# A change to a kernel

A Trainium2 kernel in raw Bass. Each change is traced through the code before it is run; then its result is given, and at the end why.

## The inputs

From the reference program:

~~~python
D_MODEL = 1024
BATCH = 1
SEQ = 256
DEPTH = 1
NSA_HEADS = 8
NSA_KV_GROUPS = 2
NSA_HPG = NSA_HEADS // NSA_KV_GROUPS
NSA_HEAD_DIM = 64
CMP_BLOCK = 32
CMP_STRIDE = 16
CMP_HIDDEN = 256
SLC_BLOCK = 64
SLC_COUNT = 16
WINDOW = 512
Q_BLOCK = 128
ROPE_THETA = 500000.0
ROPE_DIM = NSA_HEAD_DIM // 4
RET_HEADS = 4
RET_HEAD_DIM = 128
RET_CHUNK = 128
RET_ROT_BASE = 10000.0
MLP_HIDDEN = 4 * D_MODEL
NORM_EPS = 1e-6
NEG = -1e30
BIG = 1e30
NSA_Q_W = NSA_HEADS * NSA_HEAD_DIM
NSA_KV_W = NSA_KV_GROUPS * NSA_HEAD_DIM
RET_W = RET_HEADS * RET_HEAD_DIM
IN_SIZES = (NSA_Q_W, NSA_KV_W, NSA_KV_W, NSA_KV_W, NSA_KV_W, NSA_KV_W, NSA_KV_W, 3 * NSA_HEADS,
            RET_W, RET_W, RET_W, RET_W, D_MODEL, D_MODEL)
IN_WIDTH = sum(IN_SIZES)
MEM_LEN = 256
EPS = 1e-6
CHUNK = 64
SSD_D_INNER = D_MODEL
SSD_HEAD_DIM = 64
SSD_HEADS = SSD_D_INNER // SSD_HEAD_DIM
SSD_GROUPS = 2
SSD_STATE = 128
SSD_CONV = 4
SSD_CONV_CH = SSD_D_INNER + 2 * SSD_GROUPS * SSD_STATE
DT_MIN = 1e-3
def setup_inputs(seed=0):
    out = dict(first_inputs(seed))
    for name, value in second_inputs(seed + 1).items():
        if name != "x":
            out[name + "_2"] = value
    return out
def setup_inputs(seed=0):
    import zlib
    import numpy as np
    out = dict(_drawn_inputs(seed))
    spreads = {}
    factors = {'norm_mix': 2.808,
     'cmp_pos_k': 8.0,
     'cmp_pos_v': 2.811,
     'norm_mix_2': 2.838,
     'ssd_conv_b_2': 4.543,
     'ssd_norm_2': 5.445,
     'gla_b_a_2': 8.0,
     'gla_norm_2': 8.0,
     'norm_xattn_2': 8.0,
     'norm_mem_2': 8.0,
     'norm_ffn_2': 12.1,
     'norm_final_2': 8.011,
     'ssd_D_2': 8.0}
    for name, (base, spread) in spreads.items():
        noise = np.random.default_rng([zlib.crc32(name.encode()), seed]).standard_normal(out[name].shape)
        drawn = base * np.exp(spread * noise) if base else spread * noise
        out[name] = __import__('jax').numpy.asarray(drawn.astype(out[name].dtype))
    for name, factor in factors.items():
        out[name] = (out[name] * factor).astype(out[name].dtype)
    return out
~~~

## The kernel

This version passes the check below. Parts that the changes do not touch are left out, as marked.

~~~python
import math
from collections import deque, namedtuple
from contextlib import ExitStack
import numpy as np
import concourse.bass as bass
import concourse.mybir as mybir
F32 = mybir.dt.float32
F32R = mybir.dt.float32r
I32 = mybir.dt.int32
ALU = mybir.AluOpType
ACT = mybir.ActivationFunctionType
AX = mybir.AxisListType
P = 128
D = 1024
# ... lines 15 to 19 left out
ROOM = 28102
NEVER = 1 << 30
CONSTS = dict(upper=128, after=128, causal=128, cmask=30, crow=2, inv=72, keep=256, strips=30, own=8, decay=1024)
COLS = dict(norm_mix=8, norm_mlp=8, norm_mix_2=8, ssd_norm_2=8, gla_norm_2=2, norm_xattn_2=8, norm_mem_2=8,
            norm_ffn_2=8, conv_w=48, conv_b=12, gla_b=4, pe_k=16, pe_v=16)
ROWS = dict(norm_final=1024, norm_final_2=1024, ssd_dt_bias_2=16, ssd_A_log_2=16, ssd_D_2=16)
MIX, MLP, MIX2, MEM, XATTN, FFN = range(6)
SEMS = (
    "x0", "x1", "ident", "consts", "decay", "cols", "rows", "pos", "w1k", "w1v", "w2k", "w2v", "wa2", "mem", "out",
    "pe", "hi", "lo",
    "act_step", "dve_step", "pool_step",
# ... lines 31 to 37 stand in the diff
)
Group = namedtuple("Group", "bank at use")
class Tile:
    def __init__(self, i, srcs, k, n, raw, h, l, load):
        self.i, self.srcs, self.k, self.n = i, srcs, k, n
        self.raw, self.h, self.l = raw, h, l
        self.slot, self.load = i % RAW, load
        self.release = None
def offsets(sizes):
    at, out = 0, {}
# ... lines 48 to 51 left out
def bc(v, axis, shape):
    return v.unsqueeze(axis).to_broadcast(shape)
def halves(v):
    return v.rearrange("p (s n) -> p s n", s=2)
def chunks(v, n):
    return v.rearrange("p (c n) -> p c n", c=n)
class Room:
    def __init__(self, tensor, at):
        self.tensor, self.at = tensor, at
# ... lines 61 to 64 left out
def build(nc, a, out):
    with ExitStack() as ctx:
# ... lines 67 to 73 left out
        ident_, junk, half, ssq = sbuf("ident", [P, P]), sbuf("junk", [P, D]), sbuf("half", [P, 16]), sbuf("ssq", [P, 256])
        rows_rstd = sbuf("rows_rstd", [P, 256])
        final_col = sbuf("final_col", [P, 16])
        ident = ident_[:, :]
        with nc.sbuf_tensor("room", [P, ROOM], F32) as room:
            pass
        room_r = sbuf("room_r", [P, ROOM], F32R)
        psum = ctx.enter_context(nc.psum_tensor("ps", [P, 8, 512], F32))
        s = {n: ctx.enter_context(nc.semaphore("s_" + n)) for n in SEMS}
        landed = [ctx.enter_context(nc.semaphore(f"s_landed{i}")) for i in range(RAW)]
        taken = [ctx.enter_context(nc.semaphore(f"s_taken{b}")) for b in range(8)]
# ... lines 85 to 88 left out
        const, col, row = table(consts, CONSTS), table(cols, COLS), table(rows, ROWS)
        early = offsets(CONSTS)[0]["decay"][0]
        upper, after = const("upper"), const("after")
        def f32(at, n):
            return room[:, at:at + n]
# ... lines 94 to 122 left out
        half_of = lambda g: slice(64 * g, 64 * g + 64)
# ... lines 124 to 151 left out
        nsaT, retT = pair(4096, 4), pair(6144, 4)
        w1v = f32(4096, 4096).rearrange("p (j n) -> p j n", j=16)
        rqT, rkT = (chunks(r1.take(1024), 4) for _ in range(2))
        RS = chunks(rqk_all[:, 0:1536], 4)
        decay = chunks(const("decay"), 4)
        rss, rrs = stat(8), stat(8)
        ups = [pair(4096 + 1024 * i, 2) for i in range(4)]
        tmps = [chunks(f32(8192 + 512 * i, 512), 2) for i in range(4)]
        r2 = Room(room, 8192)
        craw = chunks(r2.take(3108), 12)
# ... lines 162 to 171 stand in the diff
        gq = chunks(r2.take(1024), 4)
        gk_all = r2.take(1024)
        gk = chunks(gk_all, 4)
        gv = r2.take(2048).rearrange("p (t n) -> p t n", t=2)
        a1T = r2.take(256)
        xs_all = r2.take(2048)
        at_sig = r2.at - 1024
        xs = xs_all.rearrange("p (t n) -> p t n", t=2)
        X = r2.take(2048).rearrange("p (t n) -> p t n", t=2)
# ... lines 181 to 189 stand in the diff
        gr = f32(12288, 2048).rearrange("p (t n) -> p t n", t=2)
        la, bcum = (chunks(zs_all[:, i:i + 1024], 4) for i in (0, 1024))
        kt_ = la
        kh = chunks(xs_all[:, 0:1024], 4)
        sig2 = chunks(f32(at_sig, 4096), 16)
        ST = [chunks(v, 4) for v in (gk_all[:, 0:512], gk_all[:, 512:1024], CB_all[:, 0:512])]
        ke, qe = (chunks(r2.take(512), 4) for _ in range(2))
        dec = r2.take(16)
        dec3 = dec.rearrange("p (h c) -> p h c", c=4)
        tmpg = chunks(big[:, 0, :], 4)
# ... lines 200 to 213 left out
        where = {}
# ... lines 215 to 217 left out
        def tensor(e):
            count, uses, fifo, seen = 0, [0] * 8, deque(range(8)), {}
            def need(sem, n):
                if seen.get(id(sem), 0) < n:
                    seen[id(sem)] = n
                    e.wait_ge(sem, n)
            def out_of(*names):
                for name in names:
                    need(taken[where[name].bank], where[name].use)
            def bank():
                b = fifo.popleft()
                uses[b] += 1
                if uses[b] > 1:
                    need(taken[b], uses[b] - 1)
                return b
# ... lines 233 to 240 left out
            def done(inst):
                nonlocal count
                count += 1
                inst.then_inc(s["pe"], 1)
                return count
            def ends(inst, name, b):
                where[name] = Group(b, done(inst), uses[b])
                fifo.append(b)
# ... lines 249 to 261 left out
            def group(ps, pairs):
                for i, (l, r) in enumerate(pairs):
                    last = e.matmul(ps, l, r, start=i == 0, stop=i == len(pairs) - 1)
                return last
# ... lines 266 to 332 left out
            def step(n=1):
                for _ in range(n):
                    next(fill, None)
# ... lines 336 to 456 left out
            C = psum[:, b, 0:240].rearrange("p (t i n) -> p t i n", t=2, i=4)
# ... lines 458 to 591 left out
            def last_outputs(last_tiles, own, n):
                need(s["upT"], 16 + n)
                last_own = bank()
                for t, c, ps in ((0, slice(0, 512), psum[:, own[2], :]), (1, slice(0, 256), psum[:, own[3], 0:256]),
                                 (1, slice(256, 512), psum[:, last_own, 0:256])):
                    tok, alone = slice(t * P, t * P + P), c.start == 256
# ... lines 598 to 604 left out
                    if alone:
                        ends(last, "last", last_own)
                    else:
                        ends(last, (("down", 1), 1, t), own[2 + t])
# ... lines 609 to 620 left out
            def conv():
                next(convs)
                next(convs)
            fill = chain(tm("z", w2, 0, 1024, xT, x_ready(MIX2)), fm("gq", w2, 2576, 512, xT, x_ready(MIX2)),
                         fm("gk", w2, 3088, 512, xT, x_ready(MIX2)), tm("gv", w2, 3600, 1024, xT, x_ready(MIX2)),
                         tm("r", w2, 4624, 1024, xT, x_ready(MIX2)), fm("sig2", w2, 5664, 2048, xT, x_ready(MIX2)),
                         fm(("first", 1), a["w_up_ssd_2"][0], 0, D, yT, lambda k: need(s["yT"], 4)))
            step()
            conv()
# ... lines 630 to 634 left out
            for t in range(2):
                last = e.transpose(psum[:, b, 16 * t:16 * t + 16], a1T[32:48, t * P:t * P + P], ident[32:48, 32:48])
            ends(last, "dt", b)
            conv()
            step(2)
            conv()
            step(2)
            conv()
            step(2)
            for t in range(2):
                for q in range(2):
                    need(s["silu"], 2 * q + 2)
                    turn(("xs", t, q), [cv[:, 4 * q + j, t * P:t * P + P] for j in range(4)])
# ... lines 648 to 704 stand in the diff
            need(s["wa2"], 16)
            for i in range(2):
                b = bank()
                for c in range(2):
                    h = 2 * i + c
                    last = group(psum[:, b, 256 * c:256 * c + 256], [(wa2[:, h * P:h * P + P], a1T[0:16, :])])
                ends(last, ("la", i), b)
            step(8)
            need(s["qt"], 1)
            need(s["kt"], 1)
            need(s["kh"], 1)
            for t in range(2):
                b = bank()
                c0, c1 = 2 * t * 64, 2 * t * 64 + 64
                for h in range(4):
                    o = psum[:, b, h * P:h * P + P]
                    group(o[0:64, 0:64], [(kt_[:, h, c0:c1], gq[:, h, c0:c1])])
                    group(o[0:64, 64:P], [(kh[:, h, c0:c1], gq[:, h, c1:c1 + 64])])
                    last = group(o[64:P, :], [(kt_[:, h, c1:c1 + 64], gq[:, h, c0:c1 + 64])])
                ends(last, ("ST", t), b)
# ... lines 725 to 727 left out
            for h in range(4):
                last = group(psum[:, b, h * P:h * P + P], [(ke[:, h, :], qe[:, h, :])])
            ends(last, "ST2", b)
# ... lines 731 to 736 left out
            for j in range(4):
                t, i = divmod(j, 2)
                b = bank()
                for c in range(2):
# ... lines 741 to 744 left out
                    last = group(psum[:, b, 256 * c:256 * c + 256], pairs)
                ends(last, ("o", j), b)
# ... lines 747 to 804 left out
        def scalar(e):
            hi, steps, behind, behind_at = 0, 0, iter(()), NEVER
            def step(inst):
                nonlocal steps
                steps += 1
                inst.then_inc(s["act_step"], 1)
            def settle():
                e.wait_ge(s["act_step"], steps)
            def round_tile():
# ... lines 814 to 818 left out
                e.activation(t.h, t.raw, ACT.Copy).then_inc(s["hi"], 1)
                hi += 1
            def until(v):
                nonlocal behind_at
                while True:
                    tile_at = gives_back(hi) if hi < len(tiles) else NEVER
                    if min(tile_at, behind_at) >= v:
                        return
                    if behind_at <= tile_at:
                        behind_at = next(behind, NEVER)
                    else:
                        round_tile()
# ... lines 831 to 835 left out
            def full(name):
                until(where[name].at)
                e.wait_ge(s["pe"], where[name].at)
            def emptied(inst, name):
                inst.then_inc(taken[where[name].bank], 1)
            def out_of(name):
                e.wait_ge(taken[where[name].bank], where[name].use)
# ... lines 843 to 846 left out
            def sum_of(v, t, q, u):
# ... lines 848 to 852 left out
                e.activation(junk[:, h:h + 512], v[:, t, 512 * q:512 * q + 512], ACT.Square, accum_out=sums[sq_of[u]][t][q],
                             scale=1 / 32).then_inc(s["sumsq"], 1)
            def rounds(u, q, eager=False):
                for t in range(2):
# ... lines 857 to 860 left out
                    e.activation(dst_of[u][0][:, 4 * q:4 * q + 4, t * P:t * P + P],
                                 chunks(big[:, t, 512 * q:512 * q + 512], 4), ACT.Copy).then_inc(s["xT_hi"], 1)
            def mixed(u, sig):
                for q in range(4):
                    full((("second", u), q))
                    e.wait_ge(s["mix"], 4 * u + q + 1)
                    e.activation(mixT[u][0][:, 2 * q:2 * q + 2, :], sig[:, 8 + 2 * q:10 + 2 * q, :], ACT.Copy).then_inc(s["mix_hi"], 1)
# ... lines 868 to 922 left out
            def tm_out(dst, name, blocks, u, f=ACT.Copy):
                for blk in range(blocks):
                    for t in range(2):
# ... lines 926 to 928 left out
                        e.activation(dst[:, t, 512 * blk:512 * blk + 512], psum[:, g.bank, :], f,
                                     scale=scaled(u, t)).then_inc(taken[g.bank], 1)
# ... lines 931 to 956 left out
            for c in range(2):
                inst = e.activation(hid[1][:, c, :].rearrange("p (g i n) -> p g i n", g=2, i=4),
# ... lines 959 to 965 left out
            for g in range(2):
                r, c = half_of(g), slice(15 * g, 15 * g + 15)
                inst = e.activation(kTc[r, c], psum[r, where["kTc"].bank, c], ACT.Copy)
# ... lines 969 to 975 left out
            e.activation(pc2, pc2, ACT.Exp).then_inc(s["pc_exp"], 1)
            def scores(p):
# ... lines 978 to 983 left out
                for g in range(2):
                    S = halves(psum[:, where["S", p, g].bank, 0:2 * nk])
                    for br in range(2):
                        n = 2 * g + br
                        inst = e.activation(probs_of(p)[:, g, br, :], S[:, br, :], ACT.Exp, bias=nmax[:, p, n:n + 1],
                                            scale=0.125, accum_out=psums[:, p, n:n + 1])
# ... lines 990 to 1005 left out
            for p in range(8):
# ... lines 1007 to 1011 left out
                if p in (4, 6):
                    t = (p - 4) // 2
                    full(("RO", t))
                    for h in range(4):
                        e.activation(junk[:, 512 * t + h * P:512 * t + h * P + P], psum[:, where["RO", t].bank, h * P:h * P + P], ACT.Square,
                                     accum_out=rss[:, 4 * t + h:4 * t + h + 1]).then_inc(s["ret_sq"], 1)
                if p in (5, 7):
                    t = (p - 5) // 2
                    full(("retT", t))
                    e.activation(retT[0][:, :, t * P:t * P + P], chunks(psum[:, where["retT", t].bank, :], 4),
                                 ACT.Copy).then_inc(s["retT_hi"], 1)
                if p % 4 == 3:
                    t = p // 4
                    full(("O", t))
                    e.activation(nsaT[0][:, :, t * P:t * P + P], chunks(psum[:, where["O", t].bank, :], 4),
                                 ACT.Copy).then_inc(s["oT_hi"], 1)
# ... lines 1028 to 1033 left out
            def up(q):
                full(("up", q))
                r = tmps[q % 4]
                e.activation(r, halves(psum[:, where["up", q].bank, :]), ACT.Relu).then_inc(s["up"], 1)
                if q >= 4:
                    until(where["down", 0, q - 4].at)
                    e.wait_ge(s["pe"], where["down", 0, q - 4].at)
                out_of(("up", q))
                e.activation(ups[q % 4][0], r, ACT.Copy).then_inc(s["up_hi"], 1)
# ... lines 1043 to 1045 left out
            for q in range(2):
                for t in range(2):
                    e.wait_ge(s["z"], 2 * q + t + 1)
                    c = slice(512 * q, 512 * q + 512)
                    e.activation(big[:, t, c], z[:, t, c], ACT.Square, accum_out=zsums[t][q], scale=1 / 32).then_inc(s["zsq"], 1)
            def silu(q):
                e.wait_ge(s["conv"], 2 * q + 2)
                v = cv[:, 2 * q:2 * q + 2, :]
                e.activation(v, v, ACT.Silu).then_inc(s["silu"], 1)
            def conv_in(q):
                full(("cv", q))
                out_of(("cv", q))
                for i in (2 * q, 2 * q + 1):
                    e.activation(cv[:, i, :], craw[:, i, 0:256], ACT.Identity, scale=cw[:, i, 0:1],
                                 bias=col("conv_b")[:, i:i + 1]).then_inc(s["conv_in"], 1)
# ... lines 1061 to 1064 left out
            until(where["spread", MIX2].at)
            put_behind(projections2())
            e.wait_ge(s["pad"], 1)
            conv_in(0)
            conv_in(1)
            until(where["a1dt"].at + 1)
            for t in range(2):
                e.wait_ge(s["zrstd"], t + 1)
                e.activation(x[:, t, :], z[:, t, :], ACT.Copy, scale=rstd[sq_of[MIX2]][t]).then_inc(s["y"], 1)
            conv_in(2)
            e.wait_ge(s["rows"], 80)
            e.activation(Aexp, row("ssd_A_log_2"), ACT.Exp).then_inc(s["Aexp"], 1)
            full("dt")
            e.wait_ge(s["soft_e"], 1)
            e.activation(e_, e_, ACT.Exp).then_inc(s["soft_exp"], 1)
            conv_in(3)
            until(where["cv", 3].at + 3)
            silu(0)
            silu(1)
            conv_in(4)
            silu(2)
            conv_in(5)
            for q in range(3, 6):
                silu(q)
            for t in range(2):
# ... lines 1090 to 1123 stand in the diff
            e.wait_ge(s["la_min"], 1)
            step(e.activation(tmpg, tmpg, ACT.Exp))
            settle()
            e.activation(tmpg, tmpg, ACT.Ln, bias=1.0).then_inc(s["la_ln"], 1)
            until(where["la", 1].at + 4)
            e.wait_ge(s["bcum"], 4)
            e.activation(tmpg, bcum, ACT.Exp, scale=1 / 16).then_inc(s["bexp"], 1)
            e.activation(kt_, bcum, ACT.Exp, scale=-1 / 16).then_inc(s["bexp"], 1)
            until(where["la", 1].at + 5)
            e.wait_ge(s["klast"], 1)
            e.activation(kh, kh, ACT.Exp, scale=1 / 16).then_inc(s["khexp"], 1)
            e.activation(dec.unsqueeze(2), bcum.rearrange("p h (c n) -> p (h c) n", c=4)[:, :, 63:64], ACT.Exp,
                         scale=1 / 16).then_inc(s["dec"], 1)
            until(max(where["r", 1, 1].at + 1, where["la", 1].at + 6))
# ... lines 1138 to 1143 left out
            def o_T(j):
# ... lines 1145 to 1147 left out
                e.activation(oT[0][:, c0:c0 + 4, t * P:t * P + P], chunks(gr[:, t, 512 * (j % 2):512 * (j % 2) + 512], 4),
                             ACT.Copy).then_inc(s["oT2_hi"], 1)
            for j in range(4):
                full(("o", j))
                for c in range(2):
                    e.activation(junk[:, 512 * (j % 2) + 256 * c:512 * (j % 2) + 256 * c + 256], psum[:, where["o", j].bank, 256 * c:256 * c + 256], ACT.Square,
                                 accum_out=gss[:, 2 * j + c:2 * j + c + 1]).then_inc(s["o_sum"], 1)
# ... lines 1155 to 1159 left out
            until(where["sig2", 7].at + 3)
# ... lines 1161 to 1168 left out
            for h in range(4):
                full(("xS", h))
                e.wait_ge(s["px_max"], h + 1)
                for t in range(2):
                    inst = e.activation(px[:, t, h, :], psum[:, where["xS", h].bank, 256 * t:256 * t + 256], ACT.Exp,
                                        bias=xm[:, 2 * h + t:2 * h + t + 1], scale=x_scale[:, t:t + 1],
                                        accum_out=xden[:, 2 * h + t:2 * h + t + 1])
                    if t == 0:
                        step(inst)
# ... lines 1178 to 1183 left out
            for h in range(4):
# ... lines 1185 to 1187 left out
                e.activation(oxT[0][:, 2 * h:2 * h + 2, :], halves(psum[:, where["ox", h].bank, :]),
                             ACT.Copy).then_inc(s["ox_hi"], 1)
            residual("xo", FFN)
            until(where["spread", FFN].at)
            for q in range(11):
                full(("gate", q))
                out_of(("gate", q))
                e.activation(tmps[q % 4], tmps[q % 4], ACT.Silu).then_inc(s["gated"], 1)
# ... lines 1196 to 1199 left out
                e.activation(ups[q % 4][0], tmps[q % 4], ACT.Copy).then_inc(s["up_hi"], 1)
# ... lines 1201 to 1208 left out
            e.activation(junk[:, 512:768], x[:, 1, 512:768], ACT.Square, accum_out=sums[sq_of["final"]][1][1],
                         scale=1 / 32).then_inc(s["sumsq"], 1)
            e.wait_ge(s["rstd"], 2 * nth_rstd["final"] + 1)
            e.wait_ge(s["last_row"], 2)
            e.activation(x[:, 0, 0:512], big[:, 0, 0:512], ACT.Copy, scale=rstd[sq_of["final"]][0]).then_inc(s["out_act"], 1)
# ... lines 1214 to 1218 left out
            e.activation(junk[:, 768:D], x[:, 1, 768:D], ACT.Square, accum_out=sum_D, scale=1 / 32).then_inc(s["sumsq"], 1)
            e.wait_ge(s["rstd"], 2 * nth_rstd["final"] + 2)
            e.activation(x[:, 1, 0:512], big[:, 1, 0:512], ACT.Copy, scale=rstd[sq_of["final"]][1]).then_inc(s["out_act"], 1)
# ... lines 1222 to 1225 left out
        def vector(e):
            lo, steps, behind, behind_at = 0, 0, iter(()), NEVER
            def step(inst):
                nonlocal steps
                steps += 1
                inst.then_inc(s["dve_step"], 1)
            def settle():
                e.wait_ge(s["dve_step"], steps)
            def rest_of_tile():
# ... lines 1235 to 1237 left out
                e.tensor_tensor(t.l, t.raw, t.h.bitcast(F32), ALU.subtract).then_inc(s["lo"], 1)
                lo += 1
            def until(v):
                nonlocal behind_at
                while True:
                    tile_at = gives_back(lo) if lo < len(tiles) else NEVER
                    if min(tile_at, behind_at) >= v:
                        return
                    if behind_at <= tile_at:
                        behind_at = next(behind, NEVER)
                    else:
                        rest_of_tile()
# ... lines 1250 to 1254 left out
            def full(name):
                until(where[name].at)
                e.wait_ge(s["pe"], where[name].at)
            def emptied(inst, name):
                inst.then_inc(taken[where[name].bank], 1)
            def out_of(name):
                e.wait_ge(taken[where[name].bank], where[name].use)
            def bank_of(name):
                return psum[:, where[name].bank, :]
            def tt(o, i0, i1, op):
                return e.tensor_tensor(o, i0, i1, op)
            def ts(o, i, s1, op0, s2=None, op1=None):
                return e.tensor_scalar(o, i, s1, s2, op0) if op1 is None else e.tensor_scalar(o, i, s1, s2, op0, op1)
            def stt(o, i, sc, i1, op0, op1):
                return e.scalar_tensor_tensor(out=o, in0=i, scalar=sc, in1=i1, op0=op0, op1=op1)
            def rest(src, dst, hi_sem, n, done_sem):
                e.wait_ge(s[hi_sem], n)
                tt(dst[1], src, dst[0].bitcast(F32), ALU.subtract).then_inc(s[done_sem], 1)
# ... lines 1273 to 1287 left out
            def residual(name, u, factor=None, factor_in=None, n=0):
                for q in range(2):
                    for t in range(2):
# ... lines 1291 to 1293 left out
                        if factor is None:
                            inst = tt(x[:, t, c], bank_of((name, q, t)), x[:, t, c], ALU.add)
                        else:
                            e.wait_ge(s[factor_in], n + t + 1)
                            inst = stt(x[:, t, c], bank_of((name, q, t)), factor[:, t:t + 1], x[:, t, c], ALU.mult, ALU.add)
# ... lines 1299 to 1302 left out
                if u == MIX2:
                    e.wait_ge(s["rows"], 80)
                    for q in range(2):
                        for t in range(2):
                            c = slice(512 * q, 512 * q + 512)
                            tt(z[:, t, c], x[:, t, c], row("norm_final")[:, c], ALU.mult).then_inc(s["z"], 1)
# ... lines 1309 to 1321 left out
            def gated(u, sig):
# ... lines 1323 to 1329 left out
            def mixed(u, sig):
                until(where[("first", u), 3].at + 1)
                for q in range(4):
# ... lines 1333 to 1337 left out
                    tt(g, g, f, ALU.add).then_inc(s["mix"], 1)
# ... lines 1339 to 1358 left out
            for i, quarter in enumerate((0.0, 0.25)):
# ... lines 1360 to 1376 left out
                ts(red, red, TOP, ALU.min, -TOP, ALU.max).then_inc(s["red"], 1)
            rotated = {"q_rot": 0, "r_rot": 0}
            def rotate(o1, o2, i1, i2, c, sn, shape, sem):
# ... lines 1380 to 1390 left out
                tt(o1, v[0], v[1], ALU.subtract).then_inc(s[sem], 1)
                tt(o2, v[2], v[3], ALU.add).then_inc(s[sem], 1)
# ... lines 1393 to 1416 left out
            for i, pe_col in enumerate(("pe_k", "pe_v")):
# ... lines 1418 to 1421 left out
                tt(win_b[i][:, 0:480].rearrange("p (j g c) -> p j g c", j=16, g=2), src,
                   col(pe_col).unsqueeze(2).unsqueeze(3).to_broadcast([P, 16, 2, 15]), ALU.add).then_inc(s["windows"], 1)
# ... lines 1424 to 1432 left out
            C = bank_of("cmp")[:, 0:240].rearrange("p (t i g c) -> p t g i c", t=2, i=4, g=2)
            for t in range(2):
                for g in range(2):
                    inst = stt(pc[:, t, 4 * g:4 * g + 4, :], C[:, t, g, :, :], 0.125,
# ... lines 1437 to 1445 left out
            tt(pc2, pc2, bc(mxc, 2, [P, 16, 15]), ALU.subtract).then_inc(s["pc_sub"], 1)
# ... lines 1447 to 1449 left out
            def scores(p):
# ... lines 1451 to 1453 left out
                S = both(p, nk)
# ... lines 1455 to 1460 left out
                ts(mx, mx, -0.125, ALU.mult).then_inc(s["nmax"], 1)
# ... lines 1462 to 1470 left out
            tt(pc2, pc2, cf.to_broadcast([P, 16, 15]), ALU.mult).then_inc(s["pc"], 1)
            def weigh(p):
# ... lines 1473 to 1482 left out
                tt(v, v, bc(sm, 2, [P, 4, P * (t + 1)]), ALU.mult).then_inc(s["weighed"], 1)
            scores(1)
            weigh(0)
            for p in range(8):
                if p in (5, 7):
# ... lines 1488 to 1491 left out
                    tt(ro, ro, bc(rrs[:, 4 * t:4 * t + 4], 2, [P, 4, P]), ALU.mult).then_inc(s["ret"], 2)
# ... lines 1493 to 1509 left out
                if p in (5, 7):
                    t = (p - 5) // 2
                    until(where["retT", t].at)
                    e.wait_ge(s["retT_hi"], t + 1)
                    h_, l_ = place(retT, 0, t)
                    emptied(tt(l_, chunks(bank_of(("retT", t)), 4), h_.bitcast(F32), ALU.subtract), ("retT", t))
                if p % 4 == 3:
                    t = p // 4
                    until(where["O", t].at)
                    e.wait_ge(s["oT_hi"], t + 1)
                    h_, l_ = place(nsaT, 0, t)
                    emptied(tt(l_, chunks(bank_of(("O", t)), 4), h_.bitcast(F32), ALU.subtract), ("O", t))
            mixed(0, sig1)
            residual("wo", MLP)
            for q in range(16):
# ... lines 1525 to 1527 left out
                emptied(stt(r, halves(bank_of(name)), 0.0, r, ALU.max, ALU.mult), name)
# ... lines 1529 to 1534 left out
            def conv_in(q):
                until(where["cv", q].at)
                next(into_craw, None)
            def conv(q):
                c = 2 * q
                e.wait_ge(s["conv_in"], c + 2)
                at = {}
                for j in range(1, 4):
                    for i in (c, c + 1):
                        if j > 1:
                            e.wait_ge(s["dve_step"], at[i])
                        inst = stt(cv[:, i, :], craw[:, i, j:j + 256], cw[:, i, j:j + 1], cv[:, i, :], ALU.mult, ALU.add)
                        if j < 3:
                            step(inst)
                            at[i] = steps
                        else:
                            inst.then_inc(s["conv"], 1)
            conv_in(0)
            conv_in(1)
            full("a1dt")
            emptied(tt(a1T[0:48, :], bank_of("a1dt")[0:48, 0:256], rows_rstd[0:48, :], ALU.mult), "a1dt")
            conv(0)
            conv_in(2)
            until(where["a1dt"].at + 1)
            conv(1)
            full("dt")
            emptied(tt(dt3, bank_of("dt")[:, 0:32].rearrange("p (t h) -> p t h", t=2),
                       bc(row("ssd_dt_bias_2"), 1, [P, 2, 16]), ALU.add), "dt")
            out_of("dt")
            stt(e_, dt_, -1.0, dt_, ALU.mult, ALU.min).then_inc(s["soft_e"], 1)
# ... lines 1565 to 1570 stand in the diff
            settle()
            step(e.reciprocal(s_, s_))
            settle()
            step(tt(s_, s_, e_, ALU.mult))
            settle()
            step(tt(s2_, s_, s_, ALU.mult))
            settle()
            step(ts(p_, s2_, 1 / 17, ALU.mult))
            for n in (15, 13, 11, 9, 7, 5, 3):
                settle()
                step(stt(p_, p_, 1 / n, s2_, ALU.add, ALU.mult))
            settle()
            step(stt(p_, p_, 1.0, s_, ALU.add, ALU.mult))
            settle()
            step(ts(p_, p_, 2.0, ALU.mult))
            settle()
            step(stt(dt_, dt_, 0.0, p_, ALU.max, ALU.add))
            settle()
            e.wait_ge(s["Aexp"], 1)
            stt(a3, dt3, -1.0, bc(Aexp, 1, [P, 2, 16]), ALU.mult, ALU.mult).then_inc(s["a"], 1)
            conv_in(4)
            conv(4)
# ... lines 1593 to 1621 stand in the diff
                v = bank_of(name)
# ... lines 1623 to 1642 stand in the diff
                if t:
                    x1 = X[:, 1, c]
                    full(("yx", g))
                    emptied(tt(by_head(x1), by_head(bank_of(("yx", g))), bc(e1[:, 8 * g:8 * g + 8], 2, [P, 8, 64]),
                               ALU.mult), ("yx", g))
                    out_of(("y", t, g))
                    out_of(("yx", g))
                    step(tt(y, y, x1, ALU.add))
                    settle()
                else:
                    out_of(("y", t, g))
# ... lines 1654 to 1663 stand in the diff
                   ALU.mult).then_inc(s["yT_gain"], 1)
                e.wait_ge(s["yT_hi"], n)
                h_, l_ = place(yT, 4 * g, t)
                tt(l_, v, h_.bitcast(F32), ALU.subtract).then_inc(s["yT"], 1)
# ... lines 1668 to 1681 stand in the diff
                yield from fm_out(sig2, "sig2", 8)
                yield from gated(1, sig2)
            put_behind(gates2())
            for i in range(2):
                name = ("la", i)
                full(name)
                for c in range(2):
                    h = 2 * i + c
                    inst = ts(la[:, h, :], bank_of(name)[:, 256 * c:256 * c + 256], col("gla_b")[:, h:h + 1], ALU.add)
                    if c:
                        emptied(inst, name)
                    else:
                        step(inst)
# ... lines 1695 to 1698 left out
            until(where["la", 1].at + 2)
            e.wait_ge(s["la_ln"], 1)
            step(stt(la, la, 0.0, tmpg, ALU.min, ALU.subtract))
            settle()
            for h in range(4):
                e.tensor_tensor_scan(bcum[:, h, :], const("keep"), la[:, h, :], 0.0, ALU.mult, ALU.add).then_inc(s["bcum"], 1)
            by_chunk = lambda v: v.rearrange("p h (c n) -> p (h c) n", c=4)
            until(where["la", 1].at + 4)
# ... lines 1707 to 1713 left out
            tt(by_chunk(kh), by_chunk(bcum)[:, :, 63:64].to_broadcast([P, 16, 64]), by_chunk(bcum),
               ALU.subtract).then_inc(s["klast"], 1)
            until(where["la", 1].at + 5)
            e.wait_ge(s["khexp"], 1)
            tt(kh, kh, gk, ALU.mult).then_inc(s["kh"], 1)
            e.wait_ge(s["dec"], 1)
            e.wait_ge(s["kh"], 1)
            tt(ke[:, :, 0:64], kh[:, :, 0:64], dec3[:, :, 1:2].to_broadcast([P, 4, 64]), ALU.mult).then_inc(s["e2"], 1)
            e.tensor_copy(ke[:, :, 64:P], kh[:, :, 64:P]).then_inc(s["e2"], 1)
            e.wait_ge(s["qt"], 1)
            tt(qe[:, :, 64:P], gq[:, :, 192:256], dec3[:, :, 2:3].to_broadcast([P, 4, 64]), ALU.mult).then_inc(s["e2"], 1)
            e.tensor_copy(qe[:, :, 0:64], gq[:, :, P:192]).then_inc(s["e2"], 1)
            for t in range(2):
                full(("ST", t))
                emptied(tt(ST[t], chunks(bank_of(("ST", t)), 4), bc(upper, 1, [P, 4, P]), ALU.mult), ("ST", t))
            full("ST2")
            emptied(e.tensor_copy(ST[2], chunks(bank_of("ST2"), 4)), "ST2")
            def o_T(j):
# ... lines 1732 to 1734 left out
                gain = col("gla_norm_2").unsqueeze(1).unsqueeze(3).to_broadcast([P, 2, 2, P])
# ... lines 1736 to 1738 left out
            for j in range(4):
# ... lines 1740 to 1747 left out
                tt(o.rearrange("p (h n) -> p h n", h=2), o.rearrange("p (h n) -> p h n", h=2),
                   bc(grs[:, 2 * j:2 * j + 2], 2, [P, 2, 256]), ALU.mult).then_inc(s["o_out"], 1)
# ... lines 1750 to 1760 left out
            for h in range(4):
# ... lines 1762 to 1771 left out
                tt(px[:, :, h, :], px[:, :, h, :], bc(d, 2, [P, 2, 256]), ALU.mult).then_inc(s["px"], 1)
# ... lines 1773 to 1779 left out
            for q in range(11):
# ... lines 1781 to 1785 left out
                e.wait_ge(s["gated"], q + 1)
# ... lines 1787 to 1790 left out
            def add(q, t):
# ... lines 1792 to 1811 left out
            ts(part, big[:, 1, 512:768], rstd[sq_of["final"]][1], ALU.mult).then_inc(s["out_rows"], 1)
# ... lines 1813 to 1816 left out
        def gpsimd(e):
            steps = 0
            def step(inst):
                nonlocal steps
                steps += 1
                inst.then_inc(s["pool_step"], 1)
            def settle():
                e.wait_ge(s["pool_step"], steps)
# ... lines 1825 to 1833 left out
            def spread(u, r, after):
                if after:
                    e.wait_ge(taken[where[after].bank], where[after].use)
                for t in range(2):
                    e.tensor_copy(rows_rstd[:, t * P:t * P + P], r[t].to_broadcast([P, P])).then_inc(s["spread"], 1)
# ... lines 1839 to 1860 left out
            for name in ROWS:
                v = a[name] if name.startswith("norm_final") else a[name][0]
                e.dma_start(row(name), v.partition_broadcast(P)).then_inc(s["rows"], 16)
# ... lines 1864 to 1869 left out
            e.memset(craw[:, :, 0:3], 0.0).then_inc(s["pad"], 1)
# ... lines 1871 to 1889 left out
            for j in range(4):
                e.wait_ge(s["y_sq"], j + 1)
# ... lines 1892 to 1925 left out
        def sync(e):
            xin = a["x"].rearrange("b (t p) d -> p (b t) d", p=P)
            e.dma_start(ident, a["ident"]).then_inc(s["ident"], 16)
# ... lines 1929 to 2004 left out
~~~

## The check

Each version is built for the chip and then run in the instruction-level simulator with its race detector on. The run must end, and the outputs must be finite and agree with the reference within bounds. A version can fail by a data race, a semaphore race, a deadlock, NaN or inf, wrong values, a read of memory that it has not written, or a refusal by the build. The simulator fills memory that was never written with NaN and refuses most reads of bytes that still belong to an earlier tile. The race detector takes semaphore waits and drains, with what follows from them, as order. Queue order serves between TensorE's matmuls and transposes, except in the row-tile case below; on another engine it does not order a compute instruction's write after an earlier compute instruction's read, whatever the distance. It also counts as data races, when nothing orders them, two engines on one PSUM bank and 32-partition quadrant, reads included; two matmuls from different row tiles of one tiling mode into one bank and quadrant; and two Pool instructions in which different Q7 cores both read or both write the same 16 partitions, the cores being counted from each operand's start partition. A wait on an engine's compute instruction covers its earlier compute instructions. Most reads of SBUF or PSUM bytes last written under another tensor's name are refused, padding included.

## Change 1, to the kernel above

~~~diff
--- before.py
+++ after.py
@@ -31,7 +31,7 @@
     "final_col", "gain2", "sumsq", "zsq", "rstd", "z", "zrstd", "mlp_rstd", "x_scale", "spread", "xT_hi", "xT", "y",
     "red", "trig", "q_rot", "r_rot", "gsig", "again", "no_keys", "win_end", "windows", "pc_sub", "pc_exp", "pc", "nmax", "weighed",
     "ret_sq", "ret_rstd", "ret", "oT_hi", "retT_hi", "gates", "mix", "mix_hi", "mixT", "up", "up_hi", "upT",
-    "pad", "conv_in", "conv", "silu", "gated", "Aexp", "dt", "soft_e", "soft", "soft_exp", "a", "X", "Xd", "La", "E",
+    "pad", "conv_in", "conv", "silu", "gated", "Aexp", "dt", "soft_e", "soft", "soft_exp", "a", "a_twice", "sel", "cs_hi", "decays", "X", "Xd", "E",
     "y_sq", "y_sum", "y_rstd", "y_out", "yT_gain", "yT_hi", "yT", "la", "la_min", "la_ln", "bcum", "bexp", "qt", "kt",
     "klast", "khexp", "kh", "dec", "e2", "r", "o_sum", "o_rstd", "o_out", "oT2_hi", "oT2",
     "px_max", "px", "ox_hi", "last_row", "last_sum", "out_act", "out_rows",
@@ -162,10 +162,13 @@
         cv = chunks(r2.take(3072), 12)
         cw = col("conv_w").rearrange("p (c k) -> p c k", k=4)
         small = r2.take(256)
-        dt_, e_, s_, s2_, p_, aa = (small[:, 32 * i:32 * i + 32] for i in range(6))
+        dt_, e_, s_, s2_, p_, sums_ = (small[:, 32 * i:32 * i + 32] for i in range(6))
         Aexp, e1, d0 = (small[:, 192 + 16 * i:208 + 16 * i] for i in range(3))
         dt3 = dt_.rearrange("p (t h) -> p t h", t=2)
-        a3 = aa.rearrange("p (t h) -> p t h", t=2)
+        twice = f32(8192, 256).rearrange("p (t c) -> p t c", t=2)
+        a3 = twice[:, :, 0:16]
+        sums3 = sums_.rearrange("p (t h) -> p t h", t=2)
+        cs, sel = room_r[:, 8448:8704], room_r[:, 8704:8720]
         at_zs = r2.at
         zs_all = r2.take(2048)
         zs = zs_all.rearrange("p (t n) -> p t n", t=2)
@@ -181,9 +184,9 @@
         Xd = r2.take(1024)
         CB_all = r2.take(768)
         CB = CB_all.rearrange("p (g n) -> p g n", g=2)
-        rot = [chunks(f32(8192 + 512 * i, 512), 4) for i in range(6)]
-        La, E = rot[0:3], rot[3:6]
-        quads = [(t, q) for t in range(2) for q in range(4)]
+        decays = [chunks(f32(at, 512), 4) for at in (9216, 9728, 10240, 10752, 11300, 11812)]
+        E = lambda t, q: decays[2 * (q % 3) + t]
+        diags = [(0, 0), (0, 1), (1, 0), (1, 1), (0, 2), (0, 3), (1, 2), (1, 3)]
         yss, yrs = stat(4), stat(4)
         yT = pair(4096, 8)
         oT = pair(8192, 8)
@@ -648,57 +651,66 @@
             b = bank()
             need(s["a"], 1)
             need(s["consts"], 16)
-            group(psum[:, b, 0:16], [(upper, a3[:, 1, :])])
-            ends(group(psum[:, b, 16:32], [(after, a3[:, 0, :])]), "dec", b)
+            group(psum[:, b, 0:32], [(upper, a3)])
+            ends(group(psum[:, b, 32:48], [(after, a3[:, 0, :])]), "dec", b)
             step()
             need(s["silu"], 6)
             for g in range(2):
                 b = bank()
                 group(psum[:, b, 0:256], [(cv[:, 8 + g, 0:P], cv[:, 10 + g, :])])
                 ends(group(psum[:, b, 256:384], [(cv[:, 8 + g, P:256], cv[:, 10 + g, P:256])]), ("CB", g), b)
-            def seg(i):
-                b = bank()
-                need(s["La"], i + 1)
-                for h in range(4):
-                    last = group(psum[:, b, h * P:h * P + P], [(La[i % 3][:, h, :], upper)])
-                ends(last, ("seg", i), b)
-            yb = None
-            def diag(i):
-                nonlocal yb
-                t, q = quads[i]
+            def seg(q):
+                out_of("cs")
+                need(s["sel"], 1)
+                for i in range(2):
+                    b = bank()
+                    for h in range(2):
+                        n = 4 * q + 2 * i + h
+                        last = group(psum[:, b, 256 * h:256 * h + 256], [(sel[:, n:n + 1].to_broadcast([P, P]), cs)])
+                    ends(last, ("seg", q, i), b)
+            yb = [None, None]
+            def diag(t, q):
                 g = q // 2
                 if q % 2 == 0:
-                    yb = bank()
-                need(s["E"], i + 1)
+                    yb[t] = bank()
+                need(s["E"], 2 * q + t + 1)
                 need(s["X"], t + 1)
                 for h in range(4):
                     o = 256 * (q % 2) + 64 * h
-                    last = group(psum[:, yb, o:o + 64], [(E[i % 3][:, h, :], X[:, t, 256 * q + 64 * h:256 * q + 64 * h + 64])])
+                    last = group(psum[:, yb[t], o:o + 64],
+                                 [(E(t, q)[:, h, :], X[:, t, 256 * q + 64 * h:256 * q + 64 * h + 64])])
                 if q % 2 == 0:
-                    where["diag", i] = Group(None, done(last), None)
+                    where["diag", t, q] = Group(None, done(last), None)
                     return
-                ends(last, ("y", t, g), yb)
-                where["diag", i] = where["y", t, g]
+                ends(last, ("y", t, g), yb[t])
+                where["diag", t, q] = where["y", t, g]
                 if t:
                     b = bank()
                     need(s["Xd"], 1)
                     out_of(("CB", g))
                     ends(group(psum[:, b, :], [(CB[:, g, P:256], Xd[:, 512 * g:512 * g + 512])]), ("yx", g), b)
             def y_out(t, g):
-                need(s["y_out"], 2 * t + g + 1)
+                need(s["y_out"], 2 * g + t + 1)
                 turn(("yT", t, g), [xs[:, t, 512 * g + P * j:512 * g + P * j + P] for j in range(4)])
+            b = bank()
+            need(s["a_twice"], 1)
+            for t in range(2):
+                last = group(psum[:, b, t * P:t * P + P], [(twice[:, t, :], upper)])
+            ends(last, "cs", b)
+            step()
             seg(0)
+            step()
             seg(1)
-            step(5)
-            for i in range(8):
-                if i + 2 < 8:
-                    seg(i + 2)
+            step(3)
+            for i, (t, q) in enumerate(diags):
+                if i in (1, 3):
+                    seg((i + 3) // 2)
                 step()
-                diag(i)
+                diag(t, q)
                 if i < 6:
                     step()
                 if i in (2, 4, 6):
-                    y_out(*((0, 0), (0, 1), (1, 0))[i // 2 - 1])
+                    y_out(*((0, 0), (1, 0), (0, 1))[i // 2 - 1])
             step(3)
             y_out(1, 1)
             step()
@@ -1090,34 +1102,54 @@
                 for q in range(2):
                     copy_out(xs[:, t, 512 * q:512 * q + 512], psum[:, where["xs", t, q].bank, :], ("xs", t, q))
             full("dec")
-            step(e.activation(e1, psum[:, where["dec"].bank, 0:16], ACT.Exp))
-            emptied(e.activation(d0, psum[:, where["dec"].bank, 16:32], ACT.Exp), "dec")
-            def seg(i):
-                full(("seg", i))
-                if i >= 3:
-                    until(where["diag", i - 3].at)
-                    e.wait_ge(s["pe"], where["diag", i - 3].at)
-                emptied(e.activation(E[i % 3], chunks(psum[:, where["seg", i].bank, :], 4), ACT.Exp), ("seg", i))
+            step(e.activation(sums_, psum[:, where["dec"].bank, 0:32], ACT.Copy))
+            e.wait_ge(s["pe"], where["cs"].at)
+            e.activation(cs, psum[:, where["cs"].bank, 0:256], ACT.Copy).then_inc(s["cs_hi"], 1)
+            step(e.activation(e1, psum[:, where["dec"].bank, 16:32], ACT.Exp))
+            emptied(e.activation(d0, psum[:, where["dec"].bank, 32:48], ACT.Exp), "dec")
+            settle()
+            def seg(q):
+                if q == 3:
+                    until(where["diag", 1, 0].at)
+                    e.wait_ge(s["pe"], where["diag", 1, 0].at)
+                for i in range(2):
+                    full(("seg", q, i))
+                    v = psum[:, where["seg", q, i].bank, :].rearrange("p (h t n) -> p h t n", h=2, t=2)
+                    for t in range(2):
+                        for h in range(2):
+                            n = 4 * q + 2 * i + h
+                            inst = e.activation(E(t, q)[:, 2 * i + h, :], v[:, h, t, :], ACT.Relu,
+                                                bias=sums3[:, t, n:n + 1], scale=-1.0)
+                            if t and h:
+                                emptied(inst, ("seg", q, i))
+                            else:
+                                step(inst)
+                settle()
+                for t in range(2):
+                    out_of(("seg", q, 1))
+                    e.activation(E(t, q), E(t, q), ACT.Exp, scale=-1.0).then_inc(s["decays"], 1)
+            def y_squares(t, g):
+                n = 2 * g + t
+                full(("y", t, g))
+                if t:
+                    full(("yx", g))
+                e.wait_ge(s["y_sum"], n + 1)
+                e.activation(junk[:, 512 * (n % 2):512 * (n % 2) + 512], xs[:, t, 512 * g:512 * g + 512], ACT.Square,
+                             accum_out=yss[:, n:n + 1]).then_inc(s["y_sq"], 1)
             def y_out(t, g):
                 full(("yT", t, g))
-                e.wait_ge(s["yT_gain"], 2 * t + g + 1)
+                e.wait_ge(s["yT_gain"], 2 * g + t + 1)
                 e.activation(yT[0][:, 4 * g:4 * g + 4, t * P:t * P + P], chunks(xs[:, t, 512 * g:512 * g + 512], 4),
                              ACT.Copy).then_inc(s["yT_hi"], 1)
             seg(0)
             seg(1)
             for i in range(8):
-                if i + 2 < 8:
-                    seg(i + 2)
-                t, g = i // 4, (i % 4) // 2
+                if i in (1, 3):
+                    seg((i + 3) // 2)
                 if i % 2:
-                    full(("y", t, g))
-                    if t:
-                        full(("yx", g))
-                    e.wait_ge(s["y_sum"], 2 * t + g + 1)
-                    e.activation(junk[:, 512 * g:512 * g + 512], xs[:, t, 512 * g:512 * g + 512], ACT.Square,
-                                 accum_out=yss[:, 2 * t + g:2 * t + g + 1]).then_inc(s["y_sq"], 1)
+                    y_squares(i // 2 % 2, i // 4)
                 if i in (2, 4, 6):
-                    y_out(*((0, 0), (0, 1), (1, 0))[i // 2 - 1])
+                    y_out(*((0, 0), (1, 0), (0, 1))[i // 2 - 1])
             y_out(1, 1)
             full(("la", 1))
             until(where["la", 1].at + 2)
@@ -1565,6 +1597,8 @@
             conv(2)
             conv_in(3)
             conv(3)
+            step(e.memset(twice, 0.0))
+            tt(sel, ident[:, 0:16], ident[:, 32:48], ALU.add).then_inc(s["sel"], 1)
             until(where["cv", 3].at + 3)
             e.wait_ge(s["soft_exp"], 1)
             step(ts(s_, e_, 2.0, ALU.add))
@@ -1593,29 +1627,21 @@
             conv_in(5)
             conv(5)
             e.wait_ge(s["a"], 1)
+            e.tensor_copy(twice[:, :, 32:48], a3).then_inc(s["a_twice"], 1)
             def projections2():
                 yield from fm_out(gq, "gq", 2)
                 yield from fm_out(gk, "gk", 2)
             put_behind(projections2())
-            def seg_in(i):
-                t, q = quads[i]
-                if i >= 3:
-                    until(where["seg", i - 3].at)
-                    e.wait_ge(s["pe"], where["seg", i - 3].at)
-                tt(La[i % 3], bc(after, 1, [P, 4, P]), bc(a3[:, t, 4 * q:4 * q + 4], 2, [P, 4, P]),
-                   ALU.mult).then_inc(s["La"], 1)
-            seg_in(0)
-            seg_in(1)
             by_head = lambda v: v.rearrange("p (h d) -> p h d", d=64)
             for t in range(2):
                 until(where["xs", t, 1].at)
                 out_of(("xs", t, 0))
                 out_of(("xs", t, 1))
                 tt(by_head(X[:, t, :]), by_head(xs[:, t, :]), bc(dt3[:, t, :], 2, [P, 16, 64]), ALU.mult).then_inc(s["X"], 1)
-            until(where["dec"].at)
-            out_of("dec")
-            e.wait_ge(s["X"], 1)
-            tt(by_head(Xd), by_head(X[:, 0, :]), bc(d0, 2, [P, 16, 64]), ALU.mult).then_inc(s["Xd"], 1)
+                if t == 0:
+                    rows_ = slice(32, 48)
+                    e.wait_ge(s["cs_hi"], 1)
+                    emptied(tt(cs[rows_, :], bank_of("cs")[rows_, 0:256], cs[rows_, :].bitcast(F32), ALU.subtract), "cs")
             for g in range(2):
                 name = ("CB", g)
                 full(name)
@@ -1623,20 +1649,23 @@
                 step(tt(CB[:, g, 0:P], v[:, 0:P], upper, ALU.mult))
                 step(tt(CB[:, g, 256:384], v[:, 256:384], upper, ALU.mult))
                 emptied(e.tensor_copy(CB[:, g, P:256], v[:, P:256]), name)
-            settle()
-            seg_in(2)
-            def seg(i):
-                t, q = quads[i]
-                until(where["seg", i].at)
-                out_of(("seg", i))
-                tt(E[i % 3], E[i % 3], bc(CB[:, q // 2, 256 * t:256 * t + P], 1, [P, 4, P]), ALU.mult).then_inc(s["E"], 1)
-            def diag(i):
-                t, g = i // 4, (i % 4) // 2
-                if i % 2 == 0:
-                    return
-                c, j = slice(512 * g, 512 * g + 512), 2 * t + g
+            until(where["dec"].at)
+            out_of("dec")
+            e.wait_ge(s["X"], 1)
+            tt(by_head(Xd), by_head(X[:, 0, :]), bc(d0, 2, [P, 16, 64]), ALU.mult).then_inc(s["Xd"], 1)
+            settle()
+            def seg(q):
+                for t in range(2):
+                    until(where["seg", q, 1].at)
+                    e.wait_ge(s["decays"], 2 * q + t + 1)
+                    v = E(t, q)
+                    tt(v, v, bc(CB[:, q // 2, 256 * t:256 * t + P], 1, [P, 4, P]), ALU.mult).then_inc(s["E"], 1)
+            def y_skip(t, g):
+                y = xs[:, t, 512 * g:512 * g + 512]
+                step(tt(by_head(y), by_head(y), bc(row("ssd_D_2")[:, 8 * g:8 * g + 8], 2, [P, 8, 64]), ALU.mult))
+            def y_part(t, g):
+                c = slice(512 * g, 512 * g + 512)
                 y = xs[:, t, c]
-                step(tt(by_head(y), by_head(y), bc(row("ssd_D_2")[:, 8 * g:8 * g + 8], 2, [P, 8, 64]), ALU.mult))
                 full(("y", t, g))
                 settle()
                 emptied(tt(y, bank_of(("y", t, g)), y, ALU.add), ("y", t, g))
@@ -1654,10 +1683,12 @@
                 out_of(("z", 0, t))
                 out_of(("z", 1, t))
                 tt(y, y, zs[:, t, c], ALU.mult).then_inc(s["y_sum"], 1)
-                e.wait_ge(s["y_rstd"], j + 1)
-                ts(y, y, yrs[:, j:j + 1], ALU.mult).then_inc(s["y_out"], 1)
+            def y_scaled(t, g):
+                y, n = xs[:, t, 512 * g:512 * g + 512], 2 * g + t
+                e.wait_ge(s["y_rstd"], n + 1)
+                ts(y, y, yrs[:, n:n + 1], ALU.mult).then_inc(s["y_out"], 1)
             def y_T(t, g):
-                name, n = ("yT", t, g), 2 * t + g + 1
+                name, n = ("yT", t, g), 2 * g + t + 1
                 full(name)
                 v = chunks(xs[:, t, 512 * g:512 * g + 512], 4)
                 tt(v, chunks(bank_of(name), 4), bc(col("ssd_norm_2")[:, 4 * g:4 * g + 4], 2, [P, 4, P]),
@@ -1668,14 +1699,21 @@
                 e.sem_inc(taken[where[name].bank], 1)
             seg(0)
             seg(1)
+            for t in range(2):
+                y_skip(t, 0)
             for i in range(8):
-                if i + 3 < 8:
-                    seg_in(i + 3)
-                if i + 2 < 8:
-                    seg(i + 2)
-                diag(i)
+                t, g = i // 2 % 2, i // 4
+                if i % 2:
+                    y_part(t, g)
+                    if i < 4:
+                        seg((i + 3) // 2)
+                    elif i == 5:
+                        y_skip(1, 1)
+                    y_scaled(t, g)
+                elif i == 4:
+                    y_skip(0, 1)
                 if i in (2, 4, 6):
-                    y_T(*((0, 0), (0, 1), (1, 0))[i // 2 - 1])
+                    y_T(*((0, 0), (1, 0), (0, 1))[i // 2 - 1])
             y_T(1, 1)
             e.wait_ge(s["yT"], 4)
             def gates2():
~~~

### Trace

**1. Hunks in order.**
- Semaphores: `La` goes; `a_twice`, `sel`, `cs_hi`, `decays` arrive.
- Views: `aa` becomes `sums_`; `twice` is room columns 8192..8448; `cs` is 8448..8704 and `sel` 8704..8720, both in `room_r`.
- `rot` becomes `decays`: 9216, 9728, 10240, 10752, 11300, 11812, each 512 wide.
- PE: `dec` widens to 48 columns, a `cs` group appears, `seg(q)` fills two banks, diagonals are reordered.
- ScalarE: `sums_`, `cs` copy, Relu then Exp, `y_squares`.
- VectorE: `twice` memset, `sel`, `a_twice`, `cs` low part, moved `Xd`, split `diag`, index `2g+t`.

**2. Do the formulas agree?** `group(psum[:, b, 0:32], [(upper, a3)])` gives running sums at partition m for both t; `after` on t=0 goes to 32:48. `e1` reads 16:32 (t=1) and `d0` reads 32:48, as before. For `cs`, `twice` is stationary and `upper` moves, so row c holds the running sum of column c: heads in rows 0..15, again in 32..47, zeros elsewhere. ScalarE rounds all rows into `cs`; VectorE replaces rows 32:48 by PSUM minus the rounded value. `sel[:, n]` is one at rows n and 32+n, so the product is high plus low on every partition. Relu(sums[m] − cs[j]), then Exp with scale −1, gives exp(cs[j] − cs[m]) for j ≥ m because `a3` is negative. For j < m it gives 1, which `CB`'s `upper` mask zeroes. Values match the old segment sums.

**3. Are `twice`, `sel` and `cs` laid over live `craw`?** `craw` chunks are 259 wide, so 8192..8720 covers chunks 0, 1 and the start of 2, read by `conv(0)` and `conv(1)`. Queue order on VectorE does not order the memset after those reads. `conv(3)` executes `e.wait_ge(s["dve_step"], at[i])` on later steps, and such a wait covers earlier instructions. ScalarE's reads precede `conv_in`, on which VectorE waited. Memset to `a3`: many `settle()` calls intervene. The `tensor_copy` into 32:48 follows `e.wait_ge(s["a"], 1)`. `ident` in `sel` was loaded by DMA; VectorE has already waited on PE results made with it.

**4. Who writes `cs` and `sel` under `room_r` before PE reads?** The copy writes `cs` and `sel`'s add writes `sel`, both through `room_r`. VectorE's read-modify-write waits on `cs_hi` and releases `cs` only on completion; PE's `seg` has `out_of("cs")` and `need(s["sel"], 1)`. All three operands start at partition 32, and ScalarE has finished with the bank, so there is no collision.

**5. Decay buffers.** q=0 takes 9216..10240 and q=1 takes 10240..11264, dead `craw`; ScalarE waited for all of `conv` in `silu(5)`. q=2 takes 11300..12324, which is `cv` chunks 0..3, last read by the `xs` transposes of q=0; `full(("seg", 2, 0))` is a later PE count. q=3 reuses q=0 after `e.wait_ge(s["pe"], where["diag", 1, 0].at)`, which covers `diag(0,0)` too.

**6. Does the last buffer meet `gr`?** `gr` starts at 12288 and `decays[5]` ends at 12324, so 36 columns of `gr[:, 0]` overlap. E(1,2) lives until `diag(1,2)`, the loop's seventh trip. ScalarE writes `gr` only after the ("r", blk, t) group ends on PE. The printed steps before that diagonal are 1+6+1+5+13 = 26. ScalarE's later `until(max(where["r", 1, 1].at + 1, where["la", 1].at + 6))` puts the last r group near `la`, itself after 31 printed steps. The granularity of `fill` is in left-out lines, so the first r block's end cannot be fixed exactly; an end after the diagonal fits. This stays as residual risk.

**7. Same-engine order on E.** The Relu pieces step, the last one of each bank releases it; `settle()` and `out_of(("seg", q, 1))` stand before Exp. VectorE waits for `decays` 2q+t+1, and PE for `E` 2q+t+1, in the same order of production. `sums_` is settled before `seg(0)`.

**8. Can the waits lacking `until` hang?** ScalarE waits on `where["cs"].at` and VectorE on `cs_hi` with no tile work in between. On PE between `dec` and `cs` stand one `step()`, `need(s["silu"], 6)`, two `CB` groups and `need(a_twice)`, the last already issued by VectorE. If that step takes one tile, its slot comes back at or before the step preceding the `xs` transposes, below both engines' last `until`. Four `xs`, `dec`, two `CB` and `cs` do not bring `cs` round to `dec`'s bank, which ScalarE empties only afterwards. The bank of an `xs` group is already copied out.

**9. Loop by hand.** PE trip 1: `seg(2)` then `diag(0,1)`, needing E=3 from VectorE's pre-loop `seg(1)`. VectorE trip 1: `y_part(0,0)`, `seg(2)`, `y_scaled`. ScalarE trip 1: `seg(2)`, then squares. Trip 3: PE does `seg(3)` before `diag(1,1)` (E=4); VectorE does `y_part(1,0)` before its `seg(3)`, so `yx` is never behind a missing E. Trip 5: `diag(0,3)` needs E=7, made in VectorE's trip 3. Trip 7: E=8 likewise. Only one of `yb[0]`, `yb[1]` is open at a time, since diagonals go in pairs.

**10. Reordered y.** n = 2g+t runs 0, 1, 2, 3 as (0,0), (1,0), (0,1), (1,1) in `y_sum`, `y_sq`, `y_rstd`, `y_out` and `yT_gain` alike; Pool counts j in the same order. `y_skip` overwrites `xs` after `X` read it: the `settle()` behind the `CB` steps covers both `X` products. `Xd` has `out_of("dec")` for `d0`, and the same wait covers `e1`.

**11. Operand legality.** `sel[:, n:n+1].to_broadcast([P, P])` is a zero-step stationary; 256 float32r columns stay within half a bank. `a3` is a [P, 2, 16] moving operand against a 32-column output with equal counts; the Trainium skill does not say that the ranks must agree, so a builder refusal is only a small risk.

**12. Weighing.** No certain fault is found. The riskiest new access is E(1,2) over `cv` and 36 columns of `gr`; the `cv` side is closed by `full(("seg", q, i))`, and the `gr` side rests on the r group ending late. Next come the bare waits around `cs`. The forecast is a pass.

Verdict before the run: it passes the check (chance of passing: 73 in 100).

### Result

The version failed with a data race.

~~~text
RaceCondition: Single-core race (core 0)
WRITE(room) without proper synchronization with prior op READ(room) which is PE instruction #3269, but this WRITE is only synchronized with PE instructions through #3259.
Prior Instruction I-3717 :  PE Matmult out=[dt.float32@ps_set+3264:[[4096, 128], [1, 64]]] in=[dt.float32@room_set+24804:[[28102, 128], [1, 64]], dt.float32@room_set+12196:[[28102, 128], [1, 128]]] start_tensor_calc=True stop_tensor_calc=True tile_size=(128, 128) tile_position=(0, 0)  update:S[s_pe]++1
Current Instruction I-8041 : ACT Activation wait:S[s_zrstd]>=1 out=[dt.float32@room_set+12288:[[28102, 128], [1, 512]]] in=[dt.float32@ps_set:[[4096, 128], [1, 512]], 0, dt.float32@ssq_set+50:[[256, 128], [1, 1]], 0] func=ActivationFunctionType.Copy  update:S[s_taken0]++1
~~~

## Trying a fix

Step 6 found it: `decays[5]`, 11812..12324, overlaps `gr` from 12288. PE #3269, reading 12196..12324, is the last matmul of `diag(1, 2)`; ScalarE's r copy waited only through #3259. Starting the last two buffers at 11264 and 11776 ends them at 12288.

~~~diff
--- before.py
+++ after.py
@@ -185,5 +185,5 @@
         CB_all = r2.take(768)
         CB = CB_all.rearrange("p (g n) -> p g n", g=2)
-        decays = [chunks(f32(at, 512), 4) for at in (9216, 9728, 10240, 10752, 11300, 11812)]
+        decays = [chunks(f32(9216 + 512 * i, 512), 4) for i in range(6)]
         E = lambda t, q: decays[2 * (q % 3) + t]
         diags = [(0, 0), (0, 1), (1, 0), (1, 1), (0, 2), (0, 3), (1, 2), (1, 3)]
~~~

Six buffers of 512 columns now fill 9216..12288 without overlap and stop where `gr` begins. The added 11264..11300 is the tail of `craw` chunk 11, dead once `silu(5)` has waited for `conv`; the buffers for q=1 already lie on that chunk. The `cv` chunks below remain guarded by the seg groups. No count or order of instructions changes. The main risk is a second fault in the later loop, hidden by the first. Chance of passing: 87 in 100.

The patched version passed the check.

The pass confirms that the overlap was the only fault the check met; the patched version was not run on a chip. The patch cures the fault: `decays` now ends where `gr` begins, with no wait added and nothing of the change given up. The forecast's hidden second fault did not appear. One detail of the try is loose: of the two buffers for q=1 only the second, 10752..11264, lies on `craw` chunk 11, which is enough for its argument.

## Why change 1 failed

When one engine overwrites bytes that another reads, a wait, direct or through other engines, must put the write after the last read; the architecture page of the Trainium skill calls unsynchronised access to the same memory a real hazard. No such wait stood here. Before the change, `rot` ended at 8192 + 6·512 = 11264, so these buffers did not reach `gr`. On a chip `diag(1, 2)` could read r values in place of decays (not run).

The trace in hindsight. Step 6 went wrong. It found the exact overlap, "36 columns of `gr[:, 0]` overlap", with the right lifetime, and then let "an end after the diagonal fits" carry it to a pass. That was an unchecked schedule. The `until(max(...))` it leaned on takes the later of two counts, so it does not put the last r group near `la`. The writer of columns 12288 to 12800 is in any case the first r group, by the loops of `tm_out` three before the last. The count of 26 steps before `diag(1, 2)` bounds nothing without the tile grain.

The printed code offered a better test: look for a ScalarE wait that covers `diag(1, 2)` before `gr` is written. The `q == 3` wait stops at `where["diag", 1, 0].at`, and the first certain cover in the loop is the `s["pe"]` wait inside `full(("yT", 0, 1))` in the trip with i = 6, whose transposes PE issues after `diag(1, 2)`. That `full` calls `until` before it waits, so behind work can be drained first. Step 12 therefore ranked the right access as riskiest without a line to close it. The patched version needs no such wait, since the bytes no longer meet. Step 5's `cv` reasoning holds.

To carry over. When a change moves hand-placed buffers, add start and length against every neighbouring view; an overlap that remains between engines needs waits, direct or through other engines, that put the new write after the last use of the old bytes, not a guess that the writer's group comes late.
